# A change to a kernel

A Trainium2 kernel in raw Bass. Each change is traced through the code before it is run; then its result is given, and at the end why.

## The inputs

From the reference program:

~~~python
D_MODEL = 1024
BATCH = 1
SEQ = 128
DEPTH = 2
DEC_BATCH = 1
DEC_SEQ = 128
PAST_LEN = 128
GRID_W = 64
HD = 64
A_HEADS = 8
A_KV_HEADS = 2
A_GROUP = A_HEADS // A_KV_HEADS
WINDOW = 128
BLK = 128
B_HEADS = 4
B_HD = 64
C_HEADS = 8
C_NOPE = 64
C_ROPE = 32
C_V = 64
Q_LORA = 256
KV_LORA = 128
BRANCH_A = A_HEADS * HD
BRANCH_B = B_HEADS * 2 * B_HD
BRANCH_C = C_HEADS * C_V
IN_SPLITS = (A_HEADS * HD, A_KV_HEADS * HD, A_KV_HEADS * HD,
             B_HEADS * 2 * B_HD, B_HEADS * 2 * B_HD, B_HEADS * 2 * B_HD,
             Q_LORA, KV_LORA, C_ROPE, 3 * D_MODEL)
IN_COLS = sum(IN_SPLITS)
N_EXPERTS = 64
TOP_K = 6
N_GROUPS = 8
TOPK_GROUPS = 4
F_EXPERT = 256
F_SHARED = 256
ROUTED_SCALE = 2.5
QBLK = 128
ROPE_BASE = 10000.0
EPS = 1e-6
NEG = -1e30
kernel_name = "hybrid_diffusion_prefix_trunk_step"
~~~

The reference program's inputs, by name, type and shape:

~~~text
x_prompt: float32 [1, 128, 1024]
x_sample: float32 [1, 128, 1024]
cache_swa_k: float32 [1, 2, 128, 2, 64]
cache_swa_v: float32 [1, 2, 128, 2, 64]
cache_dif_k: float32 [1, 2, 128, 4, 2, 64]
cache_dif_v: float32 [1, 2, 128, 4, 128]
cache_mla_ckv: float32 [1, 2, 128, 128]
cache_mla_kpe: float32 [1, 2, 128, 32]
c: float32 [1, 1024]
c_ctx: float32 [1024]
w_mod: float32 [2, 1024, 6144]
b_mod: float32 [2, 6144]
norm_attn_pre: float32 [2, 1024]
norm_attn_post: float32 [2, 1024]
norm_ffn_pre: float32 [2, 1024]
norm_ffn_post: float32 [2, 1024]
w_in: float32 [2, 1024, 5792]
swa_sink: float32 [2, 8]
dif_lq1: float32 [2, 64]
dif_lk1: float32 [2, 64]
dif_lq2: float32 [2, 64]
dif_lk2: float32 [2, 64]
dif_subln: float32 [2, 128]
mla_q_norm: float32 [2, 256]
mla_w_uq: float32 [2, 256, 768]
mla_kv_norm: float32 [2, 128]
mla_w_ukv: float32 [2, 128, 1024]
w_branch_a: float32 [2, 512, 1024]
w_branch_b: float32 [2, 512, 1024]
w_branch_c: float32 [2, 512, 1024]
w_out: float32 [2, 1024, 1024]
router_w: float32 [2, 1024, 64]
router_bias: float32 [2, 64]
moe_w_gate: float32 [2, 64, 1024, 256]
moe_w_up: float32 [2, 64, 1024, 256]
moe_w_down: float32 [2, 64, 256, 1024]
shared_w_gate: float32 [2, 1024, 256]
shared_w_up: float32 [2, 1024, 256]
shared_w_down: float32 [2, 256, 1024]
~~~

## The kernel

This version passes the check below. Parts that the changes do not touch are left out, as marked.

~~~python
import math
from contextlib import ExitStack
import numpy as np
import concourse.bass as bass
from concourse import mybir
from concourse.bass import ds
F32 = mybir.dt.float32
I32 = mybir.dt.int32
U32 = mybir.dt.uint32
ALU = mybir.AluOpType
ACT = mybir.ActivationFunctionType
X = mybir.AxisListType.X
P = 128
D = 1024
KC = D // P
T = 256
DEPTH = 2
GRID_W = 64
ROPE_BASE = 10000.0
EPS = 1e-6
A_HEADS, A_KV, HD = 8, 2, 64
B_HEADS = 4
C_HEADS, C_NOPE, C_ROPE, C_V = 8, 64, 32, 64
C_QK = C_NOPE + C_ROPE
Q_LORA, KV_LORA = 256, 128
N_EXPERTS, N_GROUPS, TOP_K, TOPK_GROUPS, F_EXPERT = 64, 8, 6, 4, 256
ROUTED_SCALE = 2.5
CAP = 64
ROUNDS_OF_8 = CAP // 8
HALF = D // 2
ROW = HALF + N_EXPERTS
TABLE_ROWS = 2 * T
XG = 4
QA, KA, VA = 0, 512, 640
QD, KD, VD = 768, 1280, 1792
QC, KVC, KPE, GL = 2304, 2560, 2688, 2720
RING_SLOTS = 12
LOADS = 60
EXPERT_LOADS = 3 * N_EXPERTS
ROUNDS = LOADS // RING_SLOTS
PASS_ROUNDS = EXPERT_LOADS // RING_SLOTS
MOD_BATCH = 4
L_MOD = (0, 4, 10, 16, 22, 28)
L_QA, L_KVA, L_QD, L_KD, L_VD, L_QC = (8, 9), 14, (15, 20), (21, 26), (27, 32), 33
L_GL01, L_UQ, L_GL, L_BR, L_OUT, L_SH = 34, 36, 37, 47, 53, 57
Z_JOBS, Z_QC, Z_KVC, Z_GL = 23, 9, 10, 11
PREP_JOBS = 25
NORMS = 7
SQ_PARTS = (4, 1, 1, 1, 4, 4, 4)
UNITS = 18
XR = 2 * KC
VECTOR_STEPS = 249
PASS_STEPS = 16
TAIL_STEPS = 12
ATT = [(br, t, g) for br in "ABC" for t, n in ((0, 2), (1, 4)) for g in range(n)]
def projections_out(job):
    return job + 1 + (job >= 2) + (job >= Z_KVC)
def rope_tables(dim, rows, first):
# ... lines 59 to 62 left out
    cos, sin, swap = np.ones((P, P), np.float32), np.zeros((P, P), np.float32), np.zeros((P, P), np.float32)
# ... lines 64 to 67 left out
        cos[r], sin[r] = np.cos(angle), np.sin(angle)
# ... lines 69 to 73 left out
CONSTS = ("ident", "ones", "cos_ab", "sin_ab", "swap_ab", "cos_c", "sin_c", "swap_c")
def constants():
    tables = [np.eye(P, dtype=np.float32), np.ones((P, P), np.float32)]
    tables += rope_tables(HD, P, 0)
    tables += rope_tables(C_ROPE, C_QK, C_NOPE)
    tables.append(np.tile(T - np.arange(T, dtype=np.float32), (P, 1)))
    tables.append((TABLE_ROWS + np.arange(P) // CAP).astype(np.float32)[:, None])
    lam = [[0.8 - 0.6 * math.exp(-0.3 * l), 1.0 - (0.8 - 0.6 * math.exp(-0.3 * l))] for l in range(DEPTH)]
    return np.concatenate(tables, axis=1), np.array(lam, np.float32)
def hybrid_layers(nc, a, o):
    with ExitStack() as ctx:
        def sb(name, shape, dt=F32):
            return ctx.enter_context(nc.sbuf_tensor(name, shape, dt))
        def sem(name):
            return ctx.enter_context(nc.semaphore(name))
        PS = ctx.enter_context(nc.psum_tensor("PS", [P, 8, 512], F32))
# ... lines 90 to 92 left out
        cst = {n: const[:, i * P:(i + 1) * P] for i, n in enumerate(CONSTS)}
# ... lines 94 to 118 left out
        table = nc.dram_tensor("h2_table", (TABLE_ROWS, ROW), F32, kind="Internal").ap()
        region = sb("region", [P, 23584])
        def view(at, *dims):
            n = math.prod(dims)
            v = region[:, at:at + n]
            if len(dims) == 2:
                return v.rearrange("p (a b) -> p a b", a=dims[0])
            if len(dims) == 3:
                return v.rearrange("p (a b c) -> p a b c", a=dims[0], b=dims[1])
            return v
# ... lines 129 to 139 left out
        qA = view(8192, 4, T)
        qB = view(9216, 4, T)
        qC = view(10240, C_HEADS, T)
        kA = view(12288, 384)
        kB = view(12672, B_HEADS, 384)
        kC = view(14208, C_HEADS, 384)
        vA = view(17280, 3, P)
        vB = view(17664, 3, 512)
        vC = view(19200, 3, 512)
        mod_rows = view(19200, 3, 512)
        sq_lora = view(19200, 3, T)
        prob = view(20736, 2, 512)
        probT = view(21760, 2, 512)
        rope_t = view(20736, 512)
        lam_in = view(21248, 4, HD)
        lam_t = view(21504, 2, HD)
        qcn = view(21760, 2, T)
# ... lines 157 to 187 left out
        r_most, r_np = view(2794, 1), view(2795, 1)
        def norm_scratch(at, n):
            return [region[:, at + i * n:at + (i + 1) * n] for i in range(3)]
        ring_in = [sem(f"ring_in{i}") for i in range(RING_SLOTS)]
# ... lines 192 to 198 left out
        mod_done, mod_staged, mod_tr, mod_read, mod_ready = (
            sem("mod_done"), sem("mod_staged"), sem("mod_tr"), sem("mod_read"), sem("mod_ready"))
        sq_ready, ssq_ready, ssq_read, lora_ready = (
            sem("sq_ready"), sem("ssq_ready"), sem("ssq_read"), sem("lora_ready"))
        hn_ready, h_ready = sem("hn_ready"), sem("h_ready")
        z_done, z_ev = sem("z_done"), sem("z_ev")
        gate_ready = sem("gate_ready")
        prep_done, prep_ev = sem("prep_done"), sem("prep_ev")
# ... lines 207 to 224 left out
        vector_step = sem("vector_step")
# ... lines 226 to 231 left out
        def at_layer(ap, l):
            return ap[ds(l, 1)]
        def slot_cols(n, width):
            return ring[:, n % RING_SLOTS, 0:KC * width].rearrange("p (k n) -> p k n", k=KC)
        def wide(n):
            return ring[:, n % RING_SLOTS, :].rearrange("p (k n) -> p k n", k=4)
        def down_slot(n):
            return ring[:, n % RING_SLOTS, :].rearrange("p (f n) -> p f n", f=2)
        def apart(engine):
            engine.sem_inc(taken, 1)
# ... lines 242 to 247 left out
                def load(n, dst, src, base=rounds):
                    sp.wait_ge(ring_free, (base + n // RING_SLOTS) * RING_SLOTS + n % RING_SLOTS + 1)
                    sp.dma_start(dst, src).then_inc(ring_in[n % RING_SLOTS], 16)
                def load_block(n):
                    load(n, ring[:, n % RING_SLOTS, :], blocks[ds(l, 1), n].rearrange("o p w -> p (o w)"))
                for n in range(LOADS):
                    load_block(n)
                def load_expert(n, e, part, base):
                    load(n, ring[:, n % RING_SLOTS, :], expert_blocks[ds(l, 1), ds(e, 1), part].rearrange("o e p w -> p (o e w)"), base)
                def experts_pass(base):
                    def load_gate_up(n, e, base=base):
                        load_expert(n, e, 0, base)
                        load_expert(n + 1, e, 1, base)
                    def load_down(n, e, base=base):
                        load_expert(n, e, 2, base)
# ... lines 263 to 283 left out
        def _(pool):
# ... lines 285 to 294 left out
            with pool.Fori(0, DEPTH) as l:
# ... lines 296 to 312 left out
                pool.dma_start(st_kpe[:, 0:C_NOPE], at_layer(a["cache_mla_ckv"][0], l)[:, :, 0:C_NOPE].rearrange("o s d -> s (o d)")).then_inc(caches_in, 16)
                pool.dma_start(st_kpe[:, C_NOPE:C_QK], at_layer(a["cache_mla_kpe"][0], l).rearrange("o s d -> s (o d)")).then_inc(caches_in, 16)
                pool.dma_start(vA[:, 2, :], at_layer(a["cache_swa_v"][0], l).rearrange("o s h d -> s (o h d)")).then_inc(caches_in, 16)
                pool.dma_start(vB[:, 2, :], at_layer(a["cache_dif_v"][0], l).rearrange("o s h d -> s (o h d)")).then_inc(caches_in, 16)
                pool.dma_start(w_kvk.rearrange("p k n -> p (k n)"), at_layer(a["w_kvk"], l).rearrange("o p n -> p (o n)")).then_inc(weights_in, 16)
                pool.dma_start(w_ukv.rearrange("p h n -> p (h n)"), at_layer(a["mla_w_ukv"], l).rearrange("o p n -> p (o n)")).then_inc(weights_in, 16)
                pool.wait_ge(z_ev, l * projections_out(Z_JOBS - 1) + projections_out(8))
                apart(pool)
                pool.dma_start(at_layer(o["swa_v"][0], l).rearrange("o s h d -> s (o h d)"), vA[:, 0, :]).then_inc(state_out, 16)
                pool.dma_start(at_layer(o["dif_v"][0], l).rearrange("o s h d -> s (o h d)"), vB[:, 0, :]).then_inc(state_out, 16)
                pool.wait_ge(prep_ev, l * PREP_JOBS + 14)
                apart(pool)
                pool.dma_start(at_layer(o["dif_k"][0], l).rearrange("o s h m d -> s (o h m d)"), state[:, 0:512]).then_inc(state_out, 16)
# ... lines 326 to 364 left out
        def _(pe):
            stage = view(0, 2, D)
            crow = view(2048, D)
            def transpose(out, in_, n=P):
                return pe.transpose(out, in_, ident[0:n, 0:n])
# ... lines 370 to 382 left out
            with pe.Fori(0, DEPTH) as l:
                before_l = pe.snap(passes, min_val=0, max_val=8)
                rounds = pe.snap(l * ROUNDS + before_l * PASS_ROUNDS)
                def arrived(n, base=None):
                    count = (rounds if base is None else base) + (n // RING_SLOTS + 1)
                    pe.wait_ge(ring_in[n % RING_SLOTS], count * 16)
                def sum_squares(n, src, chunks, out, frees=0):
                    before_n = sum(SQ_PARTS[:n])
                    for c in range(chunks):
                        if SQ_PARTS[n] == 4 and c % 2 == 0:
                            pe.wait_ge(sq_ready, l * sum(SQ_PARTS) + (before_n + c // 2 + 1))
                        elif SQ_PARTS[n] == 1 and c == 0:
                            pe.wait_ge(sq_ready, l * sum(SQ_PARTS) + (before_n + 1))
                        last = pe.matmul(out, ones, src[:, c, :], start=(c == 0), stop=(c == chunks - 1))
                        if c == 0 and frees:
                            release(last, frees)
                    return last
                def release(first, loads=1):
                    first.then_inc(ring_free, loads)
                MOD_BANK = (1, 5, 6)
                def mod_batch(batch, frees=0):
                    group, half = divmod(batch, 2)
                    for g in range(MOD_BATCH):
                        arrived(L_MOD[batch] + g)
                    for k in range(KC):
                        for g in range(MOD_BATCH):
                            w = slot_cols(L_MOD[batch] + g, 256)
                            last = pe.matmul(PS[32 * g:32 * g + 32, MOD_BANK[group], half * 256:half * 256 + 256], condT[:, k, :], w[:, k, :],
                                             start=(k == 0), stop=(k == KC - 1), skip_group_check=True)
                            if k == 0 and g == 0 and frees:
                                release(last, frees)
                            if k == KC - 1 and (half == 0 or g < 3):
                                release(last)
                    if half:
                        last.then_inc(mod_done, 1)
                def mod_transposes(group):
                    pe.wait_ge(mod_staged, l * 3 + group + 1)
                    for q_ in range(4):
                        last = transpose(PS[:, MOD_BANK[group], q_ * P:(q_ + 1) * P], mod_rows[:, group, q_ * P:(q_ + 1) * P])
                    last.then_inc(mod_tr, 1)
# ... lines 423 to 429 left out
                def cached_keys():
                    pe.wait_ge(caches_in, (l + 1) * 7 * 16)
                    for h in range(4):
                        last = transpose(PS[:, 2, h * P:(h + 1) * P], st_kb[:, h * P:(h + 1) * P])
                    last.then_inc(prep_done, 1)
                    transpose(PS[:, 3, 0:P], st_ka)
                    transpose(PS[:, 3, P:2 * P], st_ckv)
                    transpose(PS[0:C_QK, 3, 2 * P:3 * P], st_kpe).then_inc(prep_done, 1)
                def bank_emptied(j):
                    if j >= 2:
                        pe.wait_ge(z_ev, l * projections_out(Z_JOBS - 1) + projections_out(j - 2))
                def project(j, n, releases=1):
                    arrived(n)
                    bank_emptied(j)
                    w = slot_cols(n, 256)
                    for m in range(2):
                        for k in range(KC):
                            last = pe.matmul(PS[:, j % 2, m * T:(m + 1) * T], w[:, k, m * P:(m + 1) * P], hT[:, k, :],
                                             start=(k == 0), stop=(k == KC - 1))
                            if m == 0 and k == 0 and releases:
                                release(last)
                    last.then_inc(z_done, 1)
# ... lines 452 to 472 left out
                        last = pe.matmul(PS[:, 0, T + t * P:T + (t + 1) * P], hT[:, k, t * P:(t + 1) * P], w[:, k, P:2 * P],
                                         start=(k == 0), stop=(k == KC - 1))
                last.then_inc(z_done, 1)
                project(3, L_QD[0])
                mod_batch(3, frees=1)
                cached_keys()
                project(4, L_QD[1])
                project(5, L_KD[0])
                pe.wait_ge(mod_read, l * 3 + 1)
                mod_batch(4, frees=1)
                mod_transposes(1)
                project(6, L_KD[1], 0)
                def project_rows(j, n):
                    arrived(n)
                    bank_emptied(j)
                    w = slot_cols(n, 256)
                    for t in range(2):
                        for k in range(KC):
                            last = pe.matmul(PS[:, j % 2, t * T:(t + 1) * T], hT[:, k, t * P:(t + 1) * P], w[:, k, :],
                                             start=(k == 0), stop=(k == KC - 1))
                            if t == 0 and k == 0:
                                release(last)
                    last.then_inc(z_done, 1)
                project_rows(7, L_VD[0])
                mod_batch(5, frees=1)
                project_rows(8, L_VD[1])
                mod_transposes(2)
                project(Z_QC, L_QC)
                pe.wait_ge(weights_in, (l + 1) * 2 * 16)
                bank_emptied(Z_KVC)
                for k in range(KC):
                    last = pe.matmul(PS[:, 0, 0:T], w_kvk[:, k, 0:P], hT[:, k, :], start=(k == 0), stop=(k == KC - 1))
                    if k == 0:
                        release(last)
                for k in range(KC):
                    last = pe.matmul(PS[0:C_QK, 0, T:2 * T], w_kvk[:, k, C_NOPE:C_NOPE + C_QK], hT[:, k, :],
                                     start=(k == 0), stop=(k == KC - 1))
                last.then_inc(z_done, 1)
                def gate_job(g):
                    project(Z_GL + g, L_GL01 + g if g < 2 else L_GL + g - 2, g > 0)
                def projected(j):
                    pe.wait_ge(z_ev, l * projections_out(Z_JOBS - 1) + projections_out(j))
                def prep_bank(i):
                    if i >= 5:
                        pe.wait_ge(prep_ev, l * PREP_JOBS + i - 4)
                    return 2 + i % 5
                gate_job(0)
                pe.wait_ge(mod_read, l * 3 + 3)
                projected(6)
                for i, src in ((2, qA[:, :, P:T]), (3, qB[:, :, P:T]), (4, kB[:, :, P:T])):
                    b = prep_bank(i)
                    pe.matmul(PS[:, b, :], cst["swap_ab"], src, start=True, stop=True).then_inc(prep_done, 1)
                projected(Z_KVC)
                b = prep_bank(5)
                pe.matmul(PS[:, b, 0:P], cst["swap_ab"], kA[:, P:T], start=True, stop=True)
                pe.matmul(PS[0:C_QK, b, P:T], cst["swap_c"][0:C_QK, 0:C_QK], kC[0:C_QK, 0, P:T], start=True, stop=True).then_inc(prep_done, 1)
                b = prep_bank(6)
                for h in range(4):
                    last = transpose(PS[:, b, h * P:(h + 1) * P], kB[:, h, 0:P])
                last.then_inc(prep_done, 1)
                sum_squares(1, sq_lora, 2, PS[:, 7, 0:T]).then_inc(ssq_ready, 1)
                gate_job(1)
                pe.wait_ge(ssq_read, l * NORMS + 2)
                pe.wait_ge(sq_ready, l * sum(SQ_PARTS) + sum(SQ_PARTS[:3]))
                pe.matmul(PS[:, 7, 0:T], ones, sq_lora[:, 2, :], start=True, stop=True).then_inc(ssq_ready, 1)
                arrived(L_UQ)
                pe.wait_ge(lora_ready, l * 2 + 1)
                w = ring[:, L_UQ % RING_SLOTS, 0:2 * C_HEADS * C_QK].rearrange("p (k n) -> p k n", k=2)
                for i in range(4):
                    b = prep_bank(7 + i)
                    for h in range(2):
                        for k in range(2):
                            last = pe.matmul(PS[0:C_QK, b, h * T:(h + 1) * T], w[:, k, (2 * i + h) * C_QK:(2 * i + h + 1) * C_QK],
                                             qcn[:, k, :], start=(k == 0), stop=(k == 1))
                            if i == 0 and h == 0 and k == 0:
                                release(last)
                    last.then_inc(prep_done, 1)
                project(Z_GL + 2, L_GL)
                for i in range(2):
                    b = prep_bank(11 + i)
                    pe.wait_ge(prep_ev, l * PREP_JOBS + 9 + 2 * i)
                    pe.matmul(PS[0:C_QK, b, :], cst["swap_c"][0:C_QK, 0:C_QK], qC[0:C_QK, 4 * i:4 * i + 4, P:T],
                              start=True, stop=True).then_inc(prep_done, 1)
                pe.wait_ge(lora_ready, l * 2 + 2)
                b = prep_bank(13)
                transpose(PS[:, b, 0:P], kA[:, 0:P])
                transpose(PS[:, b, P:2 * P], ckvT[:, 0:P])
                transpose(PS[:, b, 2 * P:2 * P + C_QK], kC[0:C_QK, 0, 0:P], C_QK).then_inc(prep_done, 1)
                gate_job(3)
                for h in range(C_HEADS):
                    b = prep_bank(14 + h)
                    pe.matmul(PS[0:C_NOPE, b, 0:384], w_ukv[:, h, 0:C_NOPE], ckvT, start=True, stop=True).then_inc(prep_done, 1)
                for t in range(3):
                    b = prep_bank(22 + t)
                    pe.matmul(PS[:, b, :], ckvT[:, t * P:(t + 1) * P], w_ukv[:, :, C_NOPE:C_NOPE + C_V],
                              start=True, stop=True).then_inc(prep_done, 1)
                def scores(u):
                    br, t, g = ATT[u]
                    b = 2 + 2 * (u % 2)
                    q0, k0, kn = t * P, t * P, P + t * P
                    if u < 2:
                        pe.wait_ge(prep_ev, l * PREP_JOBS + PREP_JOBS)
                    else:
                        pe.wait_ge(prob_exp, (l * UNITS + u - 1) * 4)
# ... lines 577 to 593 left out
                def transposes(u):
                    br = ATT[u][0]
                    pe.wait_ge(prob_ready, l * UNITS + u + 1)
                    if u >= 1:
                        pe.wait_ge(probT_ready, l * UNITS + u)
                    for i in range(2 if br == "B" else 4):
                        last = transpose(PS[:, 6, i * P:(i + 1) * P], prob[:, u % 2, i * P:(i + 1) * P])
                    last.then_inc(prob_tr, 1)
# ... lines 602 to 720 left out
                    def gate_up(e, part):
                        n = part if e == 0 else 2 + 3 * (e - 1) + part
                        arrived(n, base)
                        w = ring[:, n % RING_SLOTS, :].rearrange("p (k f c) -> p k f c", k=4, f=2)
                        for k in range(4):
                            for f in range(2):
                                last = pe.matmul(PS[f * CAP:(f + 1) * CAP, e % 2, 0:2 * P], xe[:, e % 2, 2 * k + part, :], w[:, k, f, :],
                                                 start=(part == 0 and k == 0), stop=(part == 1 and k == 3), skip_group_check=True)
                                if k == 0 and f == 0 and (part == 1 or e == 1):
                                    release(last)
                        if part == 1:
                            last.then_inc(gu_done, 1)
                    def transpose_hidden(e):
                        pe.wait_ge(hid_ready, done + (e + 1))
                        transpose(PS[:, e % 2, 2 * P:3 * P], hid_rows[:, e % 2, :]).then_inc(hid_tr, 1)
# ... lines 736 to 749 left out
                    def transpose_inputs(e, frees=0):
                        pe.wait_ge(xg_in[e % XG], q * (16 * N_EXPERTS // XG) + 16 * (e // XG + 1))
                        if e >= 1:
                            pe.wait_ge(xe_ready, done + e)
                        for c in range(4):
                            last = transpose(PS[:, 3, c * P:(c + 1) * P], xg[:, e % XG, c * P:(c + 1) * P])
                            if c == 0 and frees:
                                release(last)
                        last.then_inc(xe_tr, 1)
                    def combine(e, frees=0):
                        pe.wait_ge(og_ready, done + (e + 1))
                        pe.wait_ge(hot_ready, done + (e + 1))
                        for c in range(4):
                            for half in range(2):
                                ch = 4 * half + c
                                rows = slice(half * CAP, (half + 1) * CAP)
                                last = pe.matmul(PS[:, 4 + ch // 2, (ch % 2) * T:(ch % 2 + 1) * T], og[rows, e % 2, c * P:(c + 1) * P],
                                                 hot[rows, e % 2, :], start=False, stop=True, skip_group_check=True)
                                if c == 0 and half == 0 and frees:
                                    release(last)
                        last.then_inc(comb_done, 1)
# ... lines 771 to 803 left out
        def _(act):
            def bank(b):
                return PS[:, b, :]
            def halves(b):
                return b.rearrange("p (m t) -> p m t", m=2)
            act.wait_ge(start_tr, 5)
# ... lines 810 to 812 left out
            with act.Fori(0, DEPTH) as l:
                before_l = act.snap(passes, min_val=0, max_val=8)
                def squares(dst, src):
                    act.activation(dst, src, ACT.Square).then_inc(sq_ready, 1)
                def squares_in_parts(dst, src, part_ready):
                    for part in range(4):
                        part_ready(part)
                        squares(dst[:, 2 * part:2 * part + 2, :], src[:, 2 * part:2 * part + 2, :])
                def modulate(call, dst, scale, shift):
                    act.wait_ge(mod_ready, l * 2 + call + 1)
                    for c in range(KC):
                        act.wait_ge(hn_ready, l * 2 * KC + call * KC + c + 1)
                        for t in range(2):
                            act.activation(dst[:, c, t * P:(t + 1) * P], dst[:, c, t * P:(t + 1) * P], ACT.Identity,
                                           scale=scale[:, c, t:t + 1], bias=shift[:, c, t:t + 1]).then_inc(h_ready, 1)
                def projected(j):
                    act.wait_ge(z_done, l * Z_JOBS + j + 1)
                    return bank(j % 2)
                squares_in_parts(sq_x, xT, lambda part: act.wait_ge(x_ready, l * XR + 4 * (part + 1)))
                act.wait_ge(x_ready, (l + 1) * XR)
                def stage_mod(group):
                    act.wait_ge(mod_done, l * 3 + group + 1)
                    act.activation(mod_rows[:, group, :], bank((1, 5, 6)[group]), ACT.Copy).then_inc(mod_staged, 1)
                stage_mod(0)
                modulate(0, hT, pre1, modT[:, 0:KC, :])
                for j in range(2):
                    act.activation(qA[:, 2 * j:2 * j + 2, :], halves(projected(j)), ACT.Copy).then_inc(z_ev, 1)
                b = projected(2)
                act.activation(kA[:, 0:T], b[:, 0:T], ACT.Copy).then_inc(z_ev, 1)
                act.activation(vA[:, 0:2, :], halves(b[:, T:2 * T]), ACT.Copy).then_inc(z_ev, 1)
                for j in (3, 4):
                    if j == 4:
                        stage_mod(1)
                    act.activation(qB[:, 2 * j - 6:2 * j - 4, :], halves(projected(j)), ACT.Copy).then_inc(z_ev, 1)
                for j in (5, 6):
                    act.activation(kB[:, 2 * j - 10:2 * j - 8, 0:T], halves(projected(j)), ACT.Copy).then_inc(z_ev, 1)
                for j in (7, 8):
                    if j == 8:
                        stage_mod(2)
                    act.activation(vB[:, 0:2, (j - 7) * T:(j - 6) * T], halves(projected(j)), ACT.Copy).then_inc(z_ev, 1)
                act.activation(qcT, halves(projected(Z_QC)), ACT.Copy).then_inc(z_ev, 1)
                b = projected(Z_KVC)
                act.activation(kvcT, b[:, 0:T], ACT.Copy).then_inc(z_ev, 1)
                act.activation(kC[0:C_QK, 0, 0:T], b[0:C_QK, T:2 * T], ACT.Copy).then_inc(z_ev, 1)
                act.wait_ge(z_ev, l * projections_out(Z_JOBS - 1) + projections_out(Z_KVC))
                act.wait_ge(mod_tr, l * 3 + 3)
                squares(sq_lora[:, 0:2, :], qcT)
                squares(sq_lora[:, 2, :], kvcT)
                act.wait_ge(lam_dot, l + 1)
                act.activation(lame[:, 0:2], lame[:, 2:4], ACT.Exp).then_inc(lam_exp, 1)
                def gate_exp(g):
                    act.activation(gates[:, 2 * g:2 * g + 2, :], halves(projected(Z_GL + g)), ACT.Exp, scale=-1.0).then_inc(z_ev, 1)
                for g in range(4):
                    gate_exp(g)
                def exponentiate(u):
# ... lines 868 to 881 left out
                def copy_probT(u):
                    n = 2 if ATT[u][0] == "B" else 4
                    act.wait_ge(prob_tr, l * UNITS + u + 1)
                    if u >= 2:
                        act.wait_ge(pv_done, l * UNITS + u - 1)
                    act.activation(probT[:, u % 2, 0:n * P], PS[:, 6, 0:n * P], ACT.Copy).then_inc(probT_ready, 1)
                act.wait_ge(prep_ev, l * PREP_JOBS + PREP_JOBS)
                for s in range(UNITS + 1):
                    if s < UNITS:
# ... lines 891 to 898 left out
                for j in range(4):
                    act.wait_ge(wout_done, l * 4 + j + 1)
                    act.activation(aT[:, 2 * j:2 * j + 2, :], halves(bank(4 + j)), ACT.Copy).then_inc(a_ready, 1)
                    act.wait_ge(a_ready, l * 4 + j + 1)
                    squares(sq_a[:, 2 * j:2 * j + 2, :], aT[:, 2 * j:2 * j + 2, :])
# ... lines 904 to 907 left out
                for j in range(4):
                    t, half = divmod(j, 2)
                    act.wait_ge(htok_tr, l * 4 + j + 1)
                    act.activation(h2x[:, t, half, 0:HALF], bank(4 + j), ACT.Copy).then_inc(htok_ready, 1)
                act.wait_ge(shared_gu, l * 2 + 1)
                act.activation(ssig, halves(bank(1)), ACT.Tanh, scale=0.5).then_inc(shared_tanh, 1)
# ... lines 914 to 919 left out
                    def take_inputs(e):
                        act.wait_ge(xe_tr, done + (e + 1))
                        act.activation(xe[:, e % 2].rearrange("p k s -> p (k s)"), bank(3), ACT.Copy).then_inc(xe_ready, 1)
                    def half_tanh(e):
                        act.wait_ge(gu_done, done + (e + 1))
                        if e >= 2:
                            act.wait_ge(hid_ready, done + (e - 1))
                        act.activation(th[:, e % 2, :], PS[:, e % 2, 0:P], ACT.Tanh, scale=0.5).then_inc(tanh_ready, 1)
                    def take_out(e):
                        act.wait_ge(down_done, done + (e + 1))
                        if e >= 2:
                            act.wait_ge(comb_done, done + (e - 1))
                        act.activation(og[:, e % 2, :], bank(2), ACT.Copy).then_inc(og_ready, 1)
# ... lines 933 to 950 left out
        def _(dve):
            ve = nc.vector
            class Chain:
                def __init__(self, semaphore, base):
                    self.semaphore, self.base, self.n = semaphore, base, 0
                def __call__(self, ins, own=False):
                    self.add(ins)
                    dve.wait_ge(self.semaphore, self.base + self.n)
                    if own:
                        apart(dve)
                def add(self, ins):
                    self.n += 1
                    ins.then_inc(self.semaphore, 1)
# ... lines 964 to 976 left out
            with dve.Fori(0, DEPTH) as l:
                before_l = dve.snap(passes, min_val=0, max_val=8)
                step = Chain(vector_step, l * VECTOR_STEPS)
                def per_column(v, shape, axis):
                    return v.unsqueeze(axis).broadcast_to(shape)
                def rstd(n, src, channels, scratch):
                    var, y, t = scratch
                    dve.wait_ge(ssq_ready, l * NORMS + n + 1)
                    ve.tensor_scalar(var, src, 1.0 / channels, EPS, ALU.mult, ALU.add).then_inc(ssq_read, 1)
                    dve.wait_ge(ssq_read, l * NORMS + n + 1)
                    step(ve.tensor_scalar(t.bitcast(I32), var.bitcast(I32), 1, None, ALU.arith_shift_right))
                    step(ve.tensor_scalar(y.bitcast(I32), t.bitcast(I32), -1.0, float(0x5F3759DF), ALU.mult, ALU.add))
                    for _ in range(3):
                        step(ve.scalar_tensor_tensor(out=t, in0=y, scalar=-0.5, in1=y, op0=ALU.mult, op1=ALU.mult))
                        step(ve.tensor_tensor(t, t, var, ALU.mult))
                        step(ve.scalar_tensor_tensor(out=y, in0=t, scalar=1.5, in1=y, op0=ALU.add, op1=ALU.mult))
                    return y
                def normalise_x(n, dst, src, scratch):
                    r = rstd(n, src, D, scratch)
                    for c in range(KC):
                        ve.tensor_tensor(dst[:, c, :], xT[:, c, :], r, ALU.mult).then_inc(hn_ready, 1)
                def add_normalised(n, a_, src, post, scratch, done):
                    r = rstd(n, src, D, scratch)
                    step(ve.tensor_tensor(a_, a_, per_column(r, [P, KC, T], 1), ALU.mult))
                    add_scaled(a_, post, done)
                def add_scaled(a_, post, done):
                    for c in range(KC):
                        for t in range(2):
                            xs_ = xT[:, c, t * P:(t + 1) * P]
                            ve.scalar_tensor_tensor(out=xs_, in0=a_[:, c, t * P:(t + 1) * P], scalar=post[:, c, t:t + 1], in1=xs_,
                                                    op0=ALU.mult, op1=ALU.add).then_inc(done, 1)
# ... lines 1008 to 1014 left out
                def gain(c0, n=KC):
                    return per_column(parT[:, c0:c0 + n], [P, n, 2], 2)
                def mod_add(group):
                    dve.wait_ge(mod_tr, l * 3 + group + 1)
                    src = PS[:, (1, 5, 6)[group], :].rearrange("p (a b g r) -> p a g b r", a=2, b=2, g=4)
                    for a_ in range(2):
                        m = 16 * group + 8 * a_
                        dst = modT[:, m:m + 8, :].rearrange("p (g b) t -> p g b t", b=2)
                        bias = parT[:, m:m + 8].rearrange("p (g b) -> p g b", b=2).unsqueeze(3).broadcast_to([P, 4, 2, 2])
                        ins = ve.tensor_tensor(dst, src[:, a_, :, :, 0:2], bias, ALU.add)
                        if a_ == 0:
                            step(ins)
                        else:
                            ins.then_inc(mod_read, 1)
                    dve.wait_ge(mod_read, l * 3 + group + 1)
                mod_add(0)
                ve.scalar_tensor_tensor(out=pre1[:], in0=modT[:, 8:16, :], scalar=1.0, in1=gain(48), op0=ALU.add, op1=ALU.mult).then_inc(mod_ready, 1)
                def prep(i):
                    dve.wait_ge(prep_done, l * PREP_JOBS + i + 1)
                    return PS[:, 2 + i % 5, :]
                b = prep(0)
                ve.tensor_copy(kB[:, :, T:T + P], b.rearrange("p (h s) -> p h s", h=4)).then_inc(prep_ev, 1)
                b = prep(1)
                step(ve.tensor_copy(kA[:, T:T + P], b[:, 0:P]))
                step(ve.tensor_copy(ckvT[:, T:T + P], b[:, P:2 * P]))
                ve.tensor_copy(kC[C_NOPE:C_QK, :, T:T + P], per_column(b[C_NOPE:C_QK, 2 * P:3 * P], [C_ROPE, C_HEADS, P], 1)).then_inc(prep_ev, 1)
                dve.wait_ge(lam_loaded, (l + 1) * 4 * 16)
                step(ve.tensor_tensor(lam_t, lam_in[:, 0:2, :], lam_in[:, 2:4, :], ALU.mult))
                ve.reduce_sum(lame[:, 2:4], lam_t, X).then_inc(lam_dot, 1)
                mod_add(1)
                mod_add(2)
                step(ve.scalar_tensor_tensor(out=pre2[:], in0=modT[:, 32:40, :], scalar=1.0, in1=gain(64), op0=ALU.add, op1=ALU.mult))
                step(ve.tensor_tensor(post2[:], modT[:, 40:48, :], gain(72), ALU.mult))
                ve.tensor_tensor(post1[:], modT[:, 16:24, :], gain(56), ALU.mult).then_inc(mod_ready, 1)
                dve.wait_ge(lam_exp, l + 1)
                step(ve.tensor_tensor(lame[:, 2:3], lame[:, 1:2], lame[:, 0:1], ALU.subtract))
                step(ve.tensor_tensor(lame[:, 3:4], lame[:, 2:3], lamc[:, 0:1], ALU.subtract))
                def rotate(dst, swapped, cos, sin, tmp):
                    step(ve.tensor_tensor(tmp, swapped, sin, ALU.mult))
                    step(ve.tensor_tensor(dst, dst, cos, ALU.mult))
                    return ve.tensor_tensor(dst, dst, tmp, ALU.add)
                rope4 = rope_t.rearrange("p (h s) -> p h s", h=4)
                for i, dst in ((2, qA), (3, qB), (4, kB)):
                    b = prep(i).rearrange("p (h s) -> p h s", h=4)
                    rotate(dst[:, :, P:T], b, per_column(cst["cos_ab"], [P, 4, P], 1), per_column(cst["sin_ab"], [P, 4, P], 1), rope4).then_inc(prep_ev, 1)
                    dve.wait_ge(prep_ev, l * PREP_JOBS + i + 1)
                b = prep(5)
                step(rotate(kA[:, P:T], b[:, 0:P], cst["cos_ab"], cst["sin_ab"], rope_t[:, 0:P]))
                rk = slice(C_NOPE, C_QK)
                step(rotate(kC[rk, 0, P:T], b[rk, P:T], cst["cos_c"][rk, :], cst["sin_c"][rk, :], rope_t[rk, P:T]))
                ve.tensor_copy(kC[rk, 1:C_HEADS, 0:T], kC[rk, 0:1, 0:T].broadcast_to([C_ROPE, C_HEADS - 1, T])).then_inc(prep_ev, 1)
                b = prep(6)
                ve.tensor_copy(state[:, 0:512], b).then_inc(prep_ev, 1)
                r = rstd(1, PS[:, 7, 0:T], Q_LORA, norm_scratch(19968, T))
                step(ve.scalar_tensor_tensor(out=qcn[:, 0, :], in0=qcT[:, 0, :], scalar=parT[:, 80:81], in1=r, op0=ALU.mult, op1=ALU.mult))
                ve.scalar_tensor_tensor(out=qcn[:, 1, :], in0=qcT[:, 1, :], scalar=parT[:, 81:82], in1=r, op0=ALU.mult, op1=ALU.mult).then_inc(lora_ready, 1)
                dve.wait_ge(lora_ready, l * 2 + 1)
                r = rstd(2, PS[:, 7, 0:T], KV_LORA, norm_scratch(19968, T))
                ve.scalar_tensor_tensor(out=ckvT[:, 0:T], in0=kvcT, scalar=parT[:, 82:83], in1=r, op0=ALU.mult, op1=ALU.mult).then_inc(lora_ready, 1)
                for i in range(4):
                    b = prep(7 + i)
                    ve.tensor_copy(qC[0:C_QK, 2 * i:2 * i + 2, :], b[0:C_QK, :].rearrange("p (h t) -> p h t", h=2)).then_inc(prep_ev, 1)
                dve.wait_ge(prep_ev, l * PREP_JOBS + 11)
                qk = slice(0, C_QK)
                for i in range(2):
                    b = prep(11 + i)[qk].rearrange("p (h s) -> p h s", h=4)
                    rotate(qC[qk, 4 * i:4 * i + 4, P:T], b, per_column(cst["cos_c"][qk, :], [C_QK, 4, P], 1),
                           per_column(cst["sin_c"][qk, :], [C_QK, 4, P], 1), rope4[qk]).then_inc(prep_ev, 1)
                    dve.wait_ge(prep_ev, l * PREP_JOBS + 12 + i)
                b = prep(13)
                step(ve.tensor_copy(state[:, 512:768], b[:, 0:2 * P]))
                ve.tensor_copy(state[:, 768:800], b[:, 2 * P + C_NOPE:2 * P + C_QK]).then_inc(prep_ev, 1)
                for h in range(C_HEADS):
                    b = prep(14 + h)
                    ve.tensor_copy(kC[0:C_NOPE, h, :], b[0:C_NOPE, 0:384]).then_inc(prep_ev, 1)
                for t in range(3):
                    b = prep(22 + t)
                    ve.tensor_copy(vC[:, t, :], b).then_inc(prep_ev, 1)
                def finish_gate(g):
                    dve.wait_ge(z_ev, l * projections_out(Z_JOBS - 1) + projections_out(Z_GL + g))
                    v = gates[:, 2 * g:2 * g + 2, :]
                    step(ve.tensor_scalar(v, v, 1.0, None, ALU.add))
                    ve.reciprocal(v, v).then_inc(gate_ready, 1)
# ... lines 1098 to 1132 left out
                def heads_out(u):
                    br, t, g = ATT[u]
                    dve.wait_ge(pv_done, l * UNITS + u + 1)
                    q_ = {"A": qA, "B": qB, "C": qC}[br]
                    if t == 0:
                        ins = ve.tensor_copy(q_[:, 2 * g:2 * g + 2, 0:P], PS[:, 7, 0:T].rearrange("p (h s) -> p h s", h=2))
                    else:
                        ins = ve.tensor_copy(q_[:, g, P:T], PS[:, 7, 0:P])
                    ins.then_inc(o_ready, 1)
# ... lines 1142 to 1170 left out
                FAR = 3.0e38
# ... lines 1172 to 1249 left out
                    def hidden(e):
                        dve.wait_ge(tanh_ready, done + (e + 1))
                        ve.scalar_tensor_tensor(out=act_g, in0=th[:, e % 2, :], scalar=1.0, in1=PS[:, e % 2, 0:P],
                                                op0=ALU.add, op1=ALU.mult).then_inc(expert_step, 1)
                        dve.wait_ge(expert_step, done + (e + 1))
                        ve.scalar_tensor_tensor(out=hid_rows[:, e % 2, :], in0=PS[:, e % 2, P:2 * P], scalar=xg[:, e % XG, HALF + e:HALF + e + 1],
                                                in1=act_g, op0=ALU.mult, op1=ALU.mult).then_inc(hid_ready, 1)
                    def spread(e):
                        if e >= 2:
                            dve.wait_ge(comb_done, done + (e - 1))
                        ve.tensor_scalar(hot[:, e % 2, :], tokkey, keyT[:, e:e + 1], None, ALU.is_equal).then_inc(hot_ready, 1)
                    def copy_hidden(e):
                        dve.wait_ge(hid_tr, done + (e + 1))
                        ve.tensor_copy(hid[:, e % 2, :], PS[:, e % 2, 2 * P:3 * P]).then_inc(hidT_ready, 1)
# ... lines 1264 to 1273 left out
def rows_by_partition(w):
    rows, n = w.shape[-2:]
    lead = w.shape[:-2]
    v = w.reshape(*lead, rows // P, P, n)
    return np.ascontiguousarray(np.moveaxis(v, -3, -2)).reshape(*lead, P, rows // P * n)
# ... lines 1279 to 1281 left out
        def put(n, matrix):
            packed = rows_by_partition(matrix)
            out[l, n, :, :packed.shape[-1]] = packed
# ... lines 1285 to 1308 left out
def pack_experts(w):
    def halves_of(name):
        return w[name].reshape(DEPTH, N_EXPERTS, 2, 4, P, 2, P)
    gate_up = np.stack([halves_of("moe_w_gate"), halves_of("moe_w_up")], axis=6)
    gate_up = gate_up.transpose(0, 1, 2, 4, 3, 5, 6, 7).reshape(DEPTH, N_EXPERTS, 2, P, 2048)
    down = rows_by_partition(w["moe_w_down"]).reshape(DEPTH, N_EXPERTS, 1, P, 2048)
    return np.ascontiguousarray(np.concatenate([gate_up, down], axis=2))
_INS = ["x_prompt", "x_sample", "cache_swa_k", "cache_swa_v", "cache_dif_k", "cache_dif_v", "cache_mla_ckv",
# ... lines 1317 to 1319 left out
_OUTS = {"y_prompt": (1, P, D), "y_sample": (1, P, D), "swa_k": (1, DEPTH, P, A_KV, HD), "swa_v": (1, DEPTH, P, A_KV, HD),
         "dif_k": (1, DEPTH, P, B_HEADS, 2, HD), "dif_v": (1, DEPTH, P, B_HEADS, 2 * HD), "ckv": (1, DEPTH, P, KV_LORA),
         "kpe": (1, DEPTH, P, C_ROPE)}
def kernel(**inputs):
# ... lines 1324 to 1333 left out
    ins = {name: nc.dram_tensor(f"in_{name}", v.shape, mybir.dt.from_np(v.dtype), kind="ExternalInput").ap()
           for name, v in arrays.items()}
    outs = {name: nc.dram_tensor(f"out_{name}", shape, F32, kind="ExternalOutput").ap() for name, shape in _OUTS.items()}
# ... lines 1337 to 1340 left out
~~~

## The check

Each version is built for the chip and then run in the instruction-level simulator with its race detector on. The run must end, and the outputs must be finite and agree with the reference within bounds. A version can fail by a data race, a semaphore race, a deadlock, NaN or inf, wrong values, a read of memory that it has not written, or a refusal by the build. The simulator fills memory that was never written with NaN and refuses most reads of bytes that still belong to an earlier tile.

## Change 1, to the kernel above

~~~diff
--- before.py
+++ after.py
@@ -41,9 +41,9 @@
 PASS_ROUNDS = EXPERT_LOADS // RING_SLOTS
 MOD_BATCH = 4
 L_MOD = (0, 4, 10, 16, 22, 28)
-L_QA, L_KVA, L_QD, L_KD, L_VD, L_QC = (8, 9), 14, (15, 20), (21, 26), (27, 32), 33
+L_QA, L_KVA, L_QD, L_KD, L_QC, L_VD = (8, 9), 14, (15, 20), (21, 26), 27, (32, 33)
 L_GL01, L_UQ, L_GL, L_BR, L_OUT, L_SH = 34, 36, 37, 47, 53, 57
-Z_JOBS, Z_QC, Z_KVC, Z_GL = 23, 9, 10, 11
+Z_JOBS, Z_QC, Z_KVC, Z_VD, Z_GL = 23, 7, 8, 9, 11
 PREP_JOBS = 25
 NORMS = 7
 SQ_PARTS = (4, 1, 1, 1, 4, 4, 4)
@@ -147,7 +147,7 @@
         vB = view(17664, 3, 512)
         vC = view(19200, 3, 512)
         mod_rows = view(19200, 3, 512)
-        sq_lora = view(19200, 3, T)
+        sq_lora = view(10240, 3, T)
         prob = view(20736, 2, 512)
         probT = view(21760, 2, 512)
         rope_t = view(20736, 512)
@@ -316,7 +316,7 @@
                 pool.dma_start(vB[:, 2, :], at_layer(a["cache_dif_v"][0], l).rearrange("o s h d -> s (o h d)")).then_inc(caches_in, 16)
                 pool.dma_start(w_kvk.rearrange("p k n -> p (k n)"), at_layer(a["w_kvk"], l).rearrange("o p n -> p (o n)")).then_inc(weights_in, 16)
                 pool.dma_start(w_ukv.rearrange("p h n -> p (h n)"), at_layer(a["mla_w_ukv"], l).rearrange("o p n -> p (o n)")).then_inc(weights_in, 16)
-                pool.wait_ge(z_ev, l * projections_out(Z_JOBS - 1) + projections_out(8))
+                pool.wait_ge(z_ev, l * projections_out(Z_JOBS - 1) + projections_out(Z_VD + 1))
                 apart(pool)
                 pool.dma_start(at_layer(o["swa_v"][0], l).rearrange("o s h d -> s (o h d)"), vA[:, 0, :]).then_inc(state_out, 16)
                 pool.dma_start(at_layer(o["dif_v"][0], l).rearrange("o s h d -> s (o h d)"), vB[:, 0, :]).then_inc(state_out, 16)
@@ -476,8 +476,17 @@
                 project(3, L_QD[0])
                 mod_batch(3, frees=1)
                 cached_keys()
+                def projected(j):
+                    pe.wait_ge(z_ev, l * projections_out(Z_JOBS - 1) + projections_out(j))
+                def swap_heads(i, src, job):
+                    projected(job)
+                    if i > 2:
+                        pe.wait_ge(prep_ev, l * PREP_JOBS + i)
+                    pe.matmul(PS[:, 7, :], cst["swap_ab"], src, start=True, stop=True).then_inc(prep_done, 1)
                 project(4, L_QD[1])
+                swap_heads(2, qA[:, :, P:T], 1)
                 project(5, L_KD[0])
+                swap_heads(3, qB[:, :, P:T], 4)
                 pe.wait_ge(mod_read, l * 3 + 1)
                 mod_batch(4, frees=1)
                 mod_transposes(1)
@@ -493,11 +502,8 @@
                             if t == 0 and k == 0:
                                 release(last)
                     last.then_inc(z_done, 1)
-                project_rows(7, L_VD[0])
-                mod_batch(5, frees=1)
-                project_rows(8, L_VD[1])
-                mod_transposes(2)
                 project(Z_QC, L_QC)
+                swap_heads(4, kB[:, :, P:T], 6)
                 pe.wait_ge(weights_in, (l + 1) * 2 * 16)
                 bank_emptied(Z_KVC)
                 for k in range(KC):
@@ -508,20 +514,15 @@
                     last = pe.matmul(PS[0:C_QK, 0, T:2 * T], w_kvk[:, k, C_NOPE:C_NOPE + C_QK], hT[:, k, :],
                                      start=(k == 0), stop=(k == KC - 1))
                 last.then_inc(z_done, 1)
+                mod_batch(5)
+                project_rows(Z_VD, L_VD[0])
+                mod_transposes(2)
                 def gate_job(g):
-                    project(Z_GL + g, L_GL01 + g if g < 2 else L_GL + g - 2, g > 0)
-                def projected(j):
-                    pe.wait_ge(z_ev, l * projections_out(Z_JOBS - 1) + projections_out(j))
+                    project(Z_GL + g, L_GL01 + g if g < 2 else L_GL + g - 2)
                 def prep_bank(i):
                     if i >= 5:
                         pe.wait_ge(prep_ev, l * PREP_JOBS + i - 4)
                     return 2 + i % 5
-                gate_job(0)
-                pe.wait_ge(mod_read, l * 3 + 3)
-                projected(6)
-                for i, src in ((2, qA[:, :, P:T]), (3, qB[:, :, P:T]), (4, kB[:, :, P:T])):
-                    b = prep_bank(i)
-                    pe.matmul(PS[:, b, :], cst["swap_ab"], src, start=True, stop=True).then_inc(prep_done, 1)
                 projected(Z_KVC)
                 b = prep_bank(5)
                 pe.matmul(PS[:, b, 0:P], cst["swap_ab"], kA[:, P:T], start=True, stop=True)
@@ -530,12 +531,16 @@
                 for h in range(4):
                     last = transpose(PS[:, b, h * P:(h + 1) * P], kB[:, h, 0:P])
                 last.then_inc(prep_done, 1)
+                pe.wait_ge(prep_ev, l * PREP_JOBS + 5)
                 sum_squares(1, sq_lora, 2, PS[:, 7, 0:T]).then_inc(ssq_ready, 1)
-                gate_job(1)
+                project_rows(Z_VD + 1, L_VD[1])
                 pe.wait_ge(ssq_read, l * NORMS + 2)
                 pe.wait_ge(sq_ready, l * sum(SQ_PARTS) + sum(SQ_PARTS[:3]))
                 pe.matmul(PS[:, 7, 0:T], ones, sq_lora[:, 2, :], start=True, stop=True).then_inc(ssq_ready, 1)
+                gate_job(0)
+                gate_job(1)
                 arrived(L_UQ)
+                pe.wait_ge(mod_read, l * 3 + 3)
                 pe.wait_ge(lora_ready, l * 2 + 1)
                 w = ring[:, L_UQ % RING_SLOTS, 0:2 * C_HEADS * C_QK].rearrange("p (k n) -> p k n", k=2)
                 for i in range(4):
@@ -846,18 +851,16 @@
                     act.activation(qB[:, 2 * j - 6:2 * j - 4, :], halves(projected(j)), ACT.Copy).then_inc(z_ev, 1)
                 for j in (5, 6):
                     act.activation(kB[:, 2 * j - 10:2 * j - 8, 0:T], halves(projected(j)), ACT.Copy).then_inc(z_ev, 1)
-                for j in (7, 8):
-                    if j == 8:
-                        stage_mod(2)
-                    act.activation(vB[:, 0:2, (j - 7) * T:(j - 6) * T], halves(projected(j)), ACT.Copy).then_inc(z_ev, 1)
                 act.activation(qcT, halves(projected(Z_QC)), ACT.Copy).then_inc(z_ev, 1)
                 b = projected(Z_KVC)
                 act.activation(kvcT, b[:, 0:T], ACT.Copy).then_inc(z_ev, 1)
                 act.activation(kC[0:C_QK, 0, 0:T], b[0:C_QK, T:2 * T], ACT.Copy).then_inc(z_ev, 1)
                 act.wait_ge(z_ev, l * projections_out(Z_JOBS - 1) + projections_out(Z_KVC))
-                act.wait_ge(mod_tr, l * 3 + 3)
                 squares(sq_lora[:, 0:2, :], qcT)
                 squares(sq_lora[:, 2, :], kvcT)
+                stage_mod(2)
+                for j in range(2):
+                    act.activation(vB[:, 0:2, j * T:(j + 1) * T], halves(projected(Z_VD + j)), ACT.Copy).then_inc(z_ev, 1)
                 act.wait_ge(lam_dot, l + 1)
                 act.activation(lame[:, 0:2], lame[:, 2:4], ACT.Exp).then_inc(lam_exp, 1)
                 def gate_exp(g):
@@ -1031,7 +1034,7 @@
                 ve.scalar_tensor_tensor(out=pre1[:], in0=modT[:, 8:16, :], scalar=1.0, in1=gain(48), op0=ALU.add, op1=ALU.mult).then_inc(mod_ready, 1)
                 def prep(i):
                     dve.wait_ge(prep_done, l * PREP_JOBS + i + 1)
-                    return PS[:, 2 + i % 5, :]
+                    return PS[:, 7 if 2 <= i <= 4 else 2 + i % 5, :]
                 b = prep(0)
                 ve.tensor_copy(kB[:, :, T:T + P], b.rearrange("p (h s) -> p h s", h=4)).then_inc(prep_ev, 1)
                 b = prep(1)
@@ -1041,7 +1044,19 @@
                 dve.wait_ge(lam_loaded, (l + 1) * 4 * 16)
                 step(ve.tensor_tensor(lam_t, lam_in[:, 0:2, :], lam_in[:, 2:4, :], ALU.mult))
                 ve.reduce_sum(lame[:, 2:4], lam_t, X).then_inc(lam_dot, 1)
+                def rotate(dst, swapped, cos, sin, tmp):
+                    step(ve.tensor_tensor(tmp, swapped, sin, ALU.mult))
+                    step(ve.tensor_tensor(dst, dst, cos, ALU.mult))
+                    return ve.tensor_tensor(dst, dst, tmp, ALU.add)
+                rope4 = rope_t.rearrange("p (h s) -> p h s", h=4)
+                def rotate_heads(i, dst):
+                    b = prep(i).rearrange("p (h s) -> p h s", h=4)
+                    rotate(dst[:, :, P:T], b, per_column(cst["cos_ab"], [P, 4, P], 1), per_column(cst["sin_ab"], [P, 4, P], 1), rope4).then_inc(prep_ev, 1)
+                    dve.wait_ge(prep_ev, l * PREP_JOBS + i + 1)
+                rotate_heads(2, qA)
+                rotate_heads(3, qB)
                 mod_add(1)
+                rotate_heads(4, kB)
                 mod_add(2)
                 step(ve.scalar_tensor_tensor(out=pre2[:], in0=modT[:, 32:40, :], scalar=1.0, in1=gain(64), op0=ALU.add, op1=ALU.mult))
                 step(ve.tensor_tensor(post2[:], modT[:, 40:48, :], gain(72), ALU.mult))
@@ -1049,15 +1064,6 @@
                 dve.wait_ge(lam_exp, l + 1)
                 step(ve.tensor_tensor(lame[:, 2:3], lame[:, 1:2], lame[:, 0:1], ALU.subtract))
                 step(ve.tensor_tensor(lame[:, 3:4], lame[:, 2:3], lamc[:, 0:1], ALU.subtract))
-                def rotate(dst, swapped, cos, sin, tmp):
-                    step(ve.tensor_tensor(tmp, swapped, sin, ALU.mult))
-                    step(ve.tensor_tensor(dst, dst, cos, ALU.mult))
-                    return ve.tensor_tensor(dst, dst, tmp, ALU.add)
-                rope4 = rope_t.rearrange("p (h s) -> p h s", h=4)
-                for i, dst in ((2, qA), (3, qB), (4, kB)):
-                    b = prep(i).rearrange("p (h s) -> p h s", h=4)
-                    rotate(dst[:, :, P:T], b, per_column(cst["cos_ab"], [P, 4, P], 1), per_column(cst["sin_ab"], [P, 4, P], 1), rope4).then_inc(prep_ev, 1)
-                    dve.wait_ge(prep_ev, l * PREP_JOBS + i + 1)
                 b = prep(5)
                 step(rotate(kA[:, P:T], b[:, 0:P], cst["cos_ab"], cst["sin_ab"], rope_t[:, 0:P]))
                 rk = slice(C_NOPE, C_QK)
@@ -1065,11 +1071,11 @@
                 ve.tensor_copy(kC[rk, 1:C_HEADS, 0:T], kC[rk, 0:1, 0:T].broadcast_to([C_ROPE, C_HEADS - 1, T])).then_inc(prep_ev, 1)
                 b = prep(6)
                 ve.tensor_copy(state[:, 0:512], b).then_inc(prep_ev, 1)
-                r = rstd(1, PS[:, 7, 0:T], Q_LORA, norm_scratch(19968, T))
+                r = rstd(1, PS[:, 7, 0:T], Q_LORA, norm_scratch(11008, T))
                 step(ve.scalar_tensor_tensor(out=qcn[:, 0, :], in0=qcT[:, 0, :], scalar=parT[:, 80:81], in1=r, op0=ALU.mult, op1=ALU.mult))
                 ve.scalar_tensor_tensor(out=qcn[:, 1, :], in0=qcT[:, 1, :], scalar=parT[:, 81:82], in1=r, op0=ALU.mult, op1=ALU.mult).then_inc(lora_ready, 1)
                 dve.wait_ge(lora_ready, l * 2 + 1)
-                r = rstd(2, PS[:, 7, 0:T], KV_LORA, norm_scratch(19968, T))
+                r = rstd(2, PS[:, 7, 0:T], KV_LORA, norm_scratch(11008, T))
                 ve.scalar_tensor_tensor(out=ckvT[:, 0:T], in0=kvcT, scalar=parT[:, 82:83], in1=r, op0=ALU.mult, op1=ALU.mult).then_inc(lora_ready, 1)
                 for i in range(4):
                     b = prep(7 + i)
~~~

### Trace

1. Diff by hunk.
- Constants: QC becomes load 27 and job 7, KVC job 8, VD loads 32, 33 and jobs 9, 10; gates stay at 11.
- `sq_lora` moves from 19200 to 10240 (bytes of `qC`).
- Pool's wait for the v outputs uses `Z_VD + 1`.
- PE: `swap_heads` 2, 3, 4 run early into bank 7; QC and KVC precede `mod_batch(5)`; VD jobs follow; gate 0 moves later and releases 1; a wait on `prep_ev` 5 is added and the one on `mod_read` 3 moves.
- ACT: vB copies and `stage_mod(2)` follow the squares; the `mod_tr` wait goes.
- DVE: bank 7 for preps 2 to 4; rotations 2, 3 before `mod_add(1)`, 4 before `mod_add(2)`; norm scratch goes to 11008.

2. Does the `z_ev` count still match? `projections_out(7)` = 7+1+1 = 9 and `projections_out(8)` = 11. ACT increments 1, 1, 2, 1, 1, 1, 1 for jobs 0 to 6 (8), one for QC (9), two for KVC (11), then vB gives 12 and 13. `projections_out(10)` = 13, so Pool sees both vB halves. Bank parity: KVC is job 8, hard-coded bank 0, and `bank(j % 2)` is 0. VD uses banks 1 and 0, gate 0 bank 1. All agree.

3. Do ring releases keep order? A release on a job's first matmul frees the previous load, and TensorE matmuls complete in program order by the Trainium skill's TensorE page. QC (27) frees 26; KVC's first matmul frees 27; `mod_batch(5)` has `frees=0` and, with half 1, frees 28, 29, 30; VD (32) frees 31; VD (33) frees 32; gate 0 frees 33; gate 1 frees 34; UQ frees 35. The old chain had gate 0 at zero because KVC had freed 33, so totals match. Load 31 needs 19 freed, long past. Packing of the loads (`pack_blocks`) is partly left out; it is not guessed at.

4. Are bank 7's uses ordered? `swap_heads(2)` waits `projected(1)`, `z_ev` 2. Both qA halves are written. Any earlier norm 0 result feeds `hT` through DVE and ACT before job 0 can run, so a read of it precedes. `swap_heads(3)` waits `z_ev` 6 (jobs 0 to 4) and `prep_ev` 3, so rotation 2 has left the bank. `swap_heads(4)` waits `z_ev` 8 and `prep_ev` 4. `sum_squares(1)` waits `prep_ev` 5; norm 2 waits `ssq_read` 2. Bank 7 closes, and `prep_done` stays in the order 0, 1, 2, 3, 4, 5, 6.

5. Banks 2 to 6. Prep 5 takes bank 2 after `prep_ev` 1, prep 6 bank 3 after `prep_ev` 2. Prep 7 takes bank 4; 8 and 9 take 5 and 6, which held groups 1 and 2. `pe.wait_ge(mod_read, l * 3 + 3)` stands before that loop, so DVE has read both.

6. Does the new order deadlock? DVE waits `lam_exp` before prep 5. ACT raises it only after both vB copies, so after job 10. PE issues job 10 after `prep_ev` 5, which DVE gives at rotation 4, before `mod_add(2)`. `mod_add(2)` needs `mod_tr` 3, PE's transposes after job 9; those need `mod_staged` 3, from ACT after the squares, which need only job 8. `mod_done` 3 comes from `mod_batch(5)` before job 9. Job 10 needs `z_ev` 11, already given. PE's next wait, `ssq_read` 2, needs DVE past `lam_exp`, with job 10 already issued. No cycle. `mod_add(1)` needs `mod_transposes(1)`, which PE reaches after swap 3; swap 3 needs rotation 2, which DVE does first.

7. Rotation scratch `rope_t` spans 20736 to 21248. `mod_rows` is 19200 + 1536 = 20736, so `stage_mod` does not touch it. `lam_in` starts at 21248. Rotations 2 and 3 each end in a wait on `prep_ev`. Any staging there for `cached_keys` would have been read before `prep_done` 3. The left-out views are not all known, but these neighbours are disjoint.

8. `sq_lora` occupies 10240 to 11008. ACT writes it after `z_done` 9; PE reads it under `sq_ready` waits. The removed `mod_tr` wait guarded the overlap with `mod_rows`, which is gone. DVE's first `qC` write, prep 7, waits `prep_done` 8, raised by PE after both norm matmuls. Closed.

9. Norm scratch at 11008: var 11008 to 11264, y 11264 to 11520, t 11520 to 11776. `qC` copy i=1 writes 10752 to 11264, over var; var's last read was followed by `step`. Copy i=2 writes 11264 to 11776, over y. Its last reader is the `ckvT` operation, which raises `lora_ready` to 2; DVE does not wait for that value, and PE waits only for 1 before UQ. Is the write after the read ordered? Both are VectorE instructions, with copies i=0 and i=1 between them.

10. Continuing step 9. The Trainium skill's VectorE page calls the queue strict FIFO and says a held-off next operation starts when the pipe has emptied; it warns that this does not make a read after a write safe. Here the direction is opposite: the earlier instruction only reads y, and the later one writes it three instructions on, so a late-landing write cannot reach the earlier input stream. The page also says an instruction that is not held may start earlier, but two whole copies lie between. Values are therefore safe. Whether the detector demands a semaphore for this direction the skill does not say; the neighbouring `dve.wait_ge(lora_ready, l * 2 + 1)` before the second `rstd` orders just such a pair, so some doubt stays.

11. Remaining places. `swap_ab` with `qA[:, :, P:T]` gives 4 x 128 = 512 fp32 columns, one bank. The DVE operands move unchanged apart from bank and offset. `vC` at 19200 is written at prep 22, after `mod_read` 3 reached PE. `lam_exp` values and gates keep their order.

12. Weighing. Counts, ring releases, banks and the wait graph close. The riskiest access is copy i=2 into `qC` over y, ordered only by VectorE's own queue as a write after a read. The expectation is that it is accepted and the version passes; if it fails, a data race reported on those bytes is the likeliest form.

Verdict before the run: it passes the check (chance of passing: 64 in 100).

### Result

The version failed with a data race.

~~~text
RaceCondition: Single-core race (core 0)
WRITE(region) without proper synchronization with prior op READ(region) which is DVE instruction #93, but this WRITE is only synchronized with DVE instructions through #92.
Prior Instruction I-7887 : DVE TensorScalarPtr wait:S[vector_step]>=R[DVE_tmp_7884] out=[dt.float32@region_set+22272:[[23584, 128], [1, 256]]] in=[dt.float32@region_set+5728:[[23584, 128], [1, 256]], dt.float32@parT_set+82:[[84, 128], [1, 1]], dt.float32@region_set+11264:[[23584, 128], [1, 256]]] op0=AluOpType.mult reverse0=False op1=AluOpType.mult reverse1=False apply_transpose=False is_tensor_scalar_addr=False is_scalar_tensor_tensor=True is_tensor_tensor_scan=False negate_second_output=False  update:S[lora_ready]++1
Current Instruction I-7899 : DVE TensorCopy wait:S[prep_done]>=R[DVE_tmp_7896] out=[dt.float32@region_set+11264:[[23584, 96], [1, 512]]] in=[dt.float32@PS_set+3072:[[4096, 96], [1, 512]]]  update:S[prep_ev]++1
~~~

## Trying a fix

Steps 9 and 10 found this fault. Prior I-7887 is the `ckvT` operation reading y at 11264; current I-7899 is `qC` copy i=2 writing from 11264. The message shows synchronization through DVE #92, not #93. The repair must wait for that operation's `lora_ready` increment before the copies.

~~~diff
--- before.py
+++ after.py
@@ -1078,4 +1078,5 @@
                 r = rstd(2, PS[:, 7, 0:T], KV_LORA, norm_scratch(11008, T))
                 ve.scalar_tensor_tensor(out=ckvT[:, 0:T], in0=kvcT, scalar=parT[:, 82:83], in1=r, op0=ALU.mult, op1=ALU.mult).then_inc(lora_ready, 1)
+                dve.wait_ge(lora_ready, l * 2 + 2)
                 for i in range(4):
                     b = prep(7 + i)
~~~

`lora_ready` gains two per layer, so `l * 2 + 2` is reached exactly when the `ckvT` operation completes, and its read of y then precedes every `qC` copy. The increment comes from an instruction already issued, so no wait cycle arises and no count changes. `var` and `t` already end in `step` waits. The remaining risk is a later overlap in left-out views, hidden because the run stopped here. Chance of passing: 85 in 100.

The patched version passed the check.

The run confirms that this one wait cures the fault with the moved scratch kept; the patched version was not run on a chip. The wait also stands before copies i=0 and i=1, which do not touch y. The repair did not have to come before all the copies: by the addresses, a wait just before copy i=2 would order the reported pair. The printed lines show no second place to mend.

## Why change 1 failed

The rule comes from the message: in this check a VectorE overwrite needs synchronization (a wait or an explicit drain) that covers the earlier read, even on one engine. Before the change the scratch at 19968 lay under `vC`, first written at prep 22. PE's wait for `lora_ready` `l * 2 + 2` before prep 13, followed by DVE's `prep(13)`, ordered that. Whether a chip would be harmed is unclear: no run on a chip is shown.

The trace in hindsight. Step 9 found the exact pair and the missing wait, with the right addresses. Step 10 then closed it with "Values are therefore safe", and step 12 turned that into "it is accepted". What was assumed is that the in-order queue and two copies in between satisfy the check. A race check asks for synchronization, and step 10 argued about values and left the detector's demand open.

The printed code showed the rule in use. After the first `rstd`, `dve.wait_ge(lora_ready, l * 2 + 1)` precedes the reuse of the same scratch on the same engine. A call of a `Chain` waits after its operation, and `rstd` waits on its own `ssq_read`. Step 10 quoted the first of these and left it as "some doubt". The second `rstd` had no such wait before the `qC` copies, which the same reading should have ranked as a failure; the patched version adds it and passes.

Step 10's conclusion about the chip is its own inference from queue order, not a statement that it quotes. It also names the wrong page: the words "strict FIFO" for this queue stand on the TensorE and PSUM pages, not on the VectorE page. The job and increment counts of step 2 hold on recounting.

To carry over. When scratch moves under a buffer that is written later, by another engine or by the same one, find the wait or explicit drain that covers the scratch's last read before each overlapping write; in this check VectorE's own queue order is not accepted in its place.
